# A change to a kernel

A Trainium2 kernel in raw Bass. Each change is traced through the code before it is run; then its result is given, and at the end why.

## The inputs

From the reference program:

~~~python
D_MODEL = 1024
BATCH = 1
SEQ = 512
DEPTH = 4
N_MIXERS = 3
EPS = 1e-6
N_GLA = (DEPTH + 2) // 3
N_SGU = (DEPTH + 1) // 3
N_FOX = DEPTH // 3
GLA_HEADS = 4
GLA_DK = D_MODEL // (2 * GLA_HEADS)
GLA_DV = D_MODEL // GLA_HEADS
GLA_KD = GLA_HEADS * GLA_DK
GLA_VD = GLA_HEADS * GLA_DV
GLA_RANK = 16
GLA_NORMALIZER = 16.0
GLA_CHUNK = 64
GLA_IN = 2 * GLA_KD + 2 * GLA_VD + GLA_RANK
SGU_WIDTH = D_MODEL
SGU_GROUPS = 4
SGU_GDIM = SGU_WIDTH // SGU_GROUPS
SGU_CHUNK = 128
SGU_IN = 3 * SGU_WIDTH
FOX_HEADS = 16
FOX_DH = 64
FOX_AD = FOX_HEADS * FOX_DH
FOX_BLOCK = 128
FOX_IN = 4 * FOX_AD + FOX_HEADS
FORGET_BIAS_INIT = 2.0
DEPTH_2 = 2
N_MIXERS_2 = 2
NEG_INF = -1e30
MIX_WIDTH = D_MODEL
TOK_WIDTH = 3 * MIX_WIDTH // 4
MEM_WIDTH = MIX_WIDTH // 4
DILATED_GROUPS = ((128, 1), (512, 4), (2048, 16))
ATT_HEAD_DIM = 64
ATT_HEADS = TOK_WIDTH // ATT_HEAD_DIM
HEADS_PER_GROUP = ATT_HEADS // len(DILATED_GROUPS)
BAND_BLOCK = 64
REL_BUCKETS = 32
REL_MAX_DIST = 1024
def setup_inputs(seed=0):
    out = dict(first_inputs(seed))
    for name, value in second_inputs(seed + 1).items():
        if name != "x":
            out[name + "_2"] = value
    return out
def setup_inputs(seed=0):
    import zlib
    import numpy as np
    out = dict(_drawn_inputs(seed))
    spreads = {}
    factors = {'fox_b_f': 75.176, 'dn_out_norm_2': 19.72, 'fox_g_q': 3.718, 'fox_g_k': 3.915}
    for name, (base, spread) in spreads.items():
        noise = np.random.default_rng([zlib.crc32(name.encode()), seed]).standard_normal(out[name].shape)
        drawn = base * np.exp(spread * noise) if base else spread * noise
        out[name] = jnp.asarray(drawn.astype(out[name].dtype))
    for name, factor in factors.items():
        out[name] = (out[name] * factor).astype(out[name].dtype)
    return out
~~~

## The kernel

This version passes the check below. Parts that the changes do not touch are left out, as marked.

~~~python
from contextlib import ExitStack
import concourse.bass as bass
from concourse import mybir
F32 = mybir.dt.float32
F32R = mybir.dt.float32r
I8 = mybir.dt.int8
ALU = mybir.AluOpType
ACT = mybir.ActivationFunctionType
AX = mybir.AxisListType.X
P = 128
S = 512
TT = S // P
D = 1024
KT = D // P
BW = 512
CK = 2
NS = 6
# ... lines 18 to 20 left out
GH, GDK, GDV = 4, 128, 256
GRANK = 16
LEVELS = [1, 2, 4, 8, 16, 32, 64]
SG, SGD = 4, 256
FH, FD = 16, 64
AH, AHG = 12, 4
DILS = (1, 4, 16)
HALF = 64
NBUCKET, MAXDIST = 32, 1024
MH, MD, ML = 4, 64, 256
NH = 6
# ... lines 32 to 39 left out
def program(nc, io, out):
    ctx = ExitStack()
    with ctx:
        def sb(name, shape, dt=F32):
            return ctx.enter_context(nc.sbuf_tensor(name, shape, dt))
        def sem(name):
            return ctx.enter_context(nc.semaphore(name))
        def sig(prefix, names):
            return Group(**{n: sem(f"{prefix}_{n}") for n in names.split()})
        PS = ctx.enter_context(nc.psum_tensor("PS", [P, 8, 512], F32))
        x = sb("x", [P, TT, D])
        with nc.sbuf_tensor("hT_a", [P, KT, S], F32) as hT_a, nc.sbuf_tensor("hT_b", [P, KT, S], F32) as hT_b:
            pass
        hT_hi = sb("hT_hi", [P, KT, S], F32R)
        hT_lo = sb("hT_lo", [P, KT, S], F32R)
        with nc.sbuf_tensor("w_raw", [P, NS, CK, BW], F32) as w_raw:
# ... lines 56 to 68 left out
        stat = sb("stat", [P, 64])
        tmp = sb("tmp", [P, D])
        ajunk = sb("ajunk", [P, BW])
        hf = tmp[:].rearrange("p (a s) -> p a s", a=2)
# ... lines 73 to 76 left out
        w_lodone = sem("w_lodone")
        w_used = sem("w_used")
        ps_evac = sem("ps_evac")
# ... lines 80 to 85 left out
        def then_dve(ins):
            own["dve"] += 1
            ins.then_inc(dve_own, 1)
            nc.vector.wait_ge(dve_own, own["dve"])
        def then_act(ins):
            own["act"] += 1
            ins.then_inc(act_own, 1)
            nc.scalar.wait_ge(act_own, own["act"])
# ... lines 94 to 105 left out
        def add_block(w, pieces, halves=False):
            kt = w.shape[0] // P
            first = len(chunks)
# ... lines 109 to 117 left out
        def add_out(w):
            nk = w.shape[0] // (P * CK)
            wk = w.rearrange("(k p) n -> p k n", p=P)
            ob = Group(first=len(chunks), body=[], win=[[], []], nk=nk)
# ... lines 122 to 131 left out
        def bank_set(b):
            return 4 * b.half
# ... lines 134 to 147 left out
        def act_feed(upto):
            for n in range(fed.act, min(upto + 1, len(chunks))):
                m = width(n)
                nc.scalar.wait_ge(w_landed[n % NS], landed_at[n])
                if n >= NS:
                    nc.scalar.wait_ge(w_used, n - NS + 1)
                nc.scalar.activation(w_hi[:, n % NS, :, 0:m], w_raw[:, n % NS, :, 0:m], ACT.Copy).then_inc(w_hidone, 1)
            fed.act = max(fed.act, upto + 1)
        def dve_feed(upto):
            for n in range(fed.dve, min(upto + 1, len(chunks))):
                m = width(n)
                nc.vector.wait_ge(w_hidone, n + 1)
                nc.vector.tensor_tensor(w_lo[:, n % NS, :, 0:m], w_raw[:, n % NS, :, 0:m],
                                        w_hi[:, n % NS, :, 0:m].bitcast(F32), ALU.subtract).then_inc(w_lodone, 1)
            fed.dve = max(fed.dve, upto + 1)
        def ahead(b):
            return b.last + NS - 1
# ... lines 165 to 168 left out
        def form_pass(form, n, c, k, a_hi, a_lo, start, stop):
            if form[0] == "T":
                _, bank, at = form
                w = slice(at, at + P)
                return triple(PS[:, bank, 0:a_hi.shape[2]], w_hi[:, n % NS, k, w], w_lo[:, n % NS, k, w],
                              a_hi[:, CK * c + k, :], a_lo[:, CK * c + k, :], start, stop)
            _, bank, order, t, at, m = form
            w = slice(at, at + m)
            return triple(PS[:, bank, 0:m], order(a_hi[:, CK * c + k, :], t), order(a_lo[:, CK * c + k, :], t),
                          w_hi[:, n % NS, k, w], w_lo[:, n % NS, k, w], start, stop)
        def pe_block(b, forms, a_hi, a_lo, act_ready=None):
            if b.before:
                nc.tensor.wait_ge(ps_evac, b.before.ev)
            for c in range(b.n):
                n = b.first + c
                nc.tensor.wait_ge(w_lodone, n + 1)
                if act_ready:
                    nc.tensor.wait_ge(*act_ready[c])
                for form in forms:
                    for k in range(CK):
                        mm = form_pass(form, n, c, k, a_hi, a_lo, c == 0 and k == 0, c == b.n - 1 and k == CK - 1)
                mm.then_inc(w_used, 1)
        def T_forms(b):
            return [("T", bank_set(b) + j, j * P) for j in range(4)]
        def natural_tile(a, t):
            return a[:, t * P:(t + 1) * P]
        def tok_forms(b, m=BW, at=0):
            return [("tok", bank_set(b) + t, natural_tile, t, at, m) for t in range(TT)]
# ... lines 197 to 234 left out
        NVEC = sum(m for _, m in vec_src)
        def vcol(name, at=0, n=KT):
            return vcols[:, vec[name] + at:vec[name] + at + n]
        vec_landed = sem("vec_landed")
        x_landed = sem("x_landed")
        consts = sem("consts")
        vecT_done = sem("vecT_done")
        vcols_done = sem("vcols_done")
# ... lines 243 to 250 stand in the diff
            for k in range(KT // 2):
                nc.sync.dma_start(first_mod[k], w[:, 2 * k:2 * k + 2, 0:4 * BW]).then_inc(m0_landed[k], 16)
        def act_loads():
            at = 0
            for src, n in vec_src:
                nc.scalar.dma_start(vrows[at:at + n, :], src).then_inc(vec_landed, 16)
                at += n
            nc.scalar.dma_start(conv_rows, io["dn_conv_2"].rearrange("a c (r p) -> (a c r) p", p=P)).then_inc(vec_landed, 16)
            nc.scalar.dma_start(band.table[0:NBUCKET, :], io["rel_bias_2"]).then_inc(band_in, 16)
            nc.scalar.dma_start(band.tabs[:], io["rel_onehot"].rearrange("g r n -> r g n")).then_inc(band_in, 16)
        def pool_setup():
# ... lines 262 to 270 left out
            for l, s in enumerate(LEVELS):
# ... lines 272 to 274 left out
                for v, lo, hi in ((a, 0, s - 1), (c, s, 2 * s - 1)):
# ... lines 276 to 278 left out
                    last = pool.affine_select(out=v, in_=v, compare_op=ALU.is_ge, fill=0.0, base=hi,
# ... lines 280 to 296 left out
            nc.vector.tensor_copy(conv_cols, PS[:, 7, P:P + CONV * 3 * NH])
            nc.vector.tensor_copy(identr[:], ident[0:32, 0:32])
            nc.vector.tensor_copy(vcols[:, 0:NVEC], PS[:, 7, 0:NVEC]).then_inc(vcols_done, 1)
        conv_rows = ajunk[0:CONV * 3 * NH, 0:P]
        conv_cols = vrows[:, 0:CONV * 3 * NH]
        def act_setup():
            nc.scalar.wait_ge(vcols_done, 1)
            nc.scalar.activation(cond[:], vcol("c"), ACT.Silu).then_inc(cond_done, 1)
# ... lines 305 to 313 stand in the diff
        m0_used = sem("m0_used")
        m_used = sem("m_used")
        m_row = sem("m_row")
        mfin = sem("mfin")
        modc_done = sem("modc_done")
        G_done = sem("G_done")
        macc_zero = sem("macc_zero")
        NMC = MB * KT
        MS = 4
        first = ExitStack()
        mraw = first.enter_context(nc.sbuf_tensor("mraw", [P, MS, 1, BW], F32))
        macc = first.enter_context(nc.sbuf_tensor("macc", [P, 3 * D], F32))
        G = first.enter_context(nc.sbuf_tensor("G", [P, D], F32))
        def region(stack, **shapes):
            e = ExitStack()
            made = {n: e.enter_context(nc.sbuf_tensor(f"{stack}_{n}", v[0], v[1] if len(v) > 1 else F32))
                    for n, v in shapes.items()}
            e.close()
            return Group(**made)
        start = region("start", xn=([P, TT, D],), mod=([P, 4, 4 * BW],), pad=([P, 2, BW],), tabs=([NBUCKET + 1, 3, 512],),
                       rows=([AHG, 3, 512],), table=([NBUCKET + 1, AH],))
        band = start
# ... lines 336 to 373 left out
        def dve_mod(s, b):
            if b >= len(mod_columns(s)):
                return
            if b == 0:
                nc.vector.wait_ge(m_row, mod_rows(s))
            m = mod_columns(s)[b][1]
            acc = macc[:, m * BW:(m + 1) * BW]
            for k in range(KT):
                n = (s - 1) * NMC + b * KT + k
                nc.vector.wait_ge(p_landed[n % MS], 16 * (n // MS + 1))
                nc.vector.scalar_tensor_tensor(out=acc, in0=mraw[:, n % MS, 0, :], scalar=cond[:, k:k + 1], in1=acc,
                                               op0=ALU.mult, op1=ALU.add).then_inc(m_used, 1)
                nc.vector.wait_ge(m_used, n + 1)
# ... lines 387 to 400 left out
        def dve_modfin(s, banks):
            v = PS[:, banks[0], 0:4 * KT].rearrange("p (j e) -> p j e", e=2)[:, :, 0]
            nc.vector.wait_ge(mfin, s + 1)
            if s < DEPTH:
                nc.vector.tensor_copy(modc[:, s % 2, 1, :], v[:, 0:KT])
                nc.vector.scalar_tensor_tensor(out=modc[:, s % 2, 0, :], in0=v[:, KT:2 * KT], scalar=1.0,
                                               in1=vcol("pre", KT * s), op0=ALU.add, op1=ALU.mult).then_inc(modc_done, 1)
            if s >= 1:
                for j in range(2):
# ... lines 410 to 416 stand in the diff
            q.region_free = (trans.tr, TT * (m + 1))
# ... lines 418 to 426 stand in the diff
                    nc.scalar.wait_ge(q.pre.tr, q.tb + nt)
                if k >= 2:
                    nc.scalar.wait_ge(q.pre.split, q.kb + k - 1)
                nc.scalar.activation(hf[:, k % 2, 0:nt * P], PS[:, k, 0:nt * P], ACT.Identity, scale=scale[:, k:k + 1],
                                     bias=0.0).then_inc(q.pre.hf, 1)
        def pre_dve(q, a_hi, a_lo, src, nt):
            for t in range(nt):
                nc.vector.wait_ge(q.pre.sd, q.tb + t + 1)
                then_dve(nc.vector.reciprocal(q.st[:, 12 + t:13 + t], q.st[:, 8 + t:9 + t]))
                nc.vector.tensor_scalar(q.xn[:, t, :], src[:, t, :], q.st[:, 12 + t:13 + t], None, ALU.mult).then_inc(q.pre.xnd, 1)
# ... lines 437 to 449 left out
        def trans_pe(cur, nxt, L):
            t_ = nc.tensor
            n0 = TT * L
# ... lines 453 to 542 left out
                    turn(2)
                unit(0, 2, 4)
                if cur:
                    turn(3)
                unit(1, 2, 4)
                unit(2, 0, 4)
                unit(3, 0, 4)
        def trans_act(cur, nxt, L):
# ... lines 551 to 574 stand in the diff
                if n0 + t:
                    a.wait_ge(trans.sp, n0 + t)
                if t == 0 and nxt.modulated:
                    a.wait_ge(*nxt.modulated)
                for k in range(KT):
                    ins = a.activation(tmp[:, k * P:(k + 1) * P], PS[:, 2 * t + k // 4, (k % 4) * P:(k % 4 + 1) * P],
                                       ACT.Identity, scale=nxt.scale[:, k:k + 1],
                                       bias=nxt.bias[:, k:k + 1] if nxt.bias is not None else 0.0)
                ins.then_inc(trans.ev, 1)
            f = nxt.ins[0].first if nxt else None
            if not nxt:
# ... lines 586 to 611 left out
        def trans_dve(cur, nxt, L):
            v = nc.vector
            n0 = TT * L
            def post(t):
# ... lines 616 to 621 left out
                for h in range(2):
                    ins = v.scalar_tensor_tensor(out=y[:, h * BW:(h + 1) * BW], in0=PS[:, 2 * t + h, :],
# ... lines 624 to 631 left out
            def split(t):
# ... lines 633 to 656 left out
            normed(1)
            split(0)
            post(2)
            split(1)
            normed(2)
            post(3)
            dve_feed(f + 2)
            normed(3)
# ... lines 665 to 715 stand in the diff
                    mm.then_inc(q.ot, 1)
                for h, g in heads:
# ... lines 718 to 723 stand in the diff
                    for l in range(NE):
                        c = NE * g + l
                        if c >= 2:
                            pe_.wait_ge(q.cp, c - 1)
                        if l:
                            pe_.wait_ge(q.kq, c + 1)
                        for t in range(TT):
                            ts = slice(t * P, (t + 1) * P)
# ... lines 732 to 744 stand in the diff
                    mm.then_inc(q.kv, 1)
                    if g:
                        pe_.wait_ge(q.on, g)
                    pe_.wait_ge(q.cp, NE * (g + 1))
                    pe_.wait_ge(q.qx, g + 1)
                    for t in range(TT):
                        o = PS[:, 5 + t // 2, (t % 2) * GDV:(t % 2 + 1) * GDV]
                        mm = pe_.matmul(o, r.AT[:, t, :], r.v[:, t, h * GDV:(h + 1) * GDV], start=True, stop=t == 0)
                        if t:
# ... lines 754 to 795 stand in the diff
                                a.wait_ge(q.kv, g)
                            a.activation(r.KXT[:].rearrange("p t s -> p (t s)"), PS[:, 2, :], ACT.Copy).then_inc(q.kxs, 1)
# ... lines 798 to 816 stand in the diff
                    for l in range(NE):
# ... lines 818 to 823 stand in the diff
                                            bt[:, :, P - 1:P].to_broadcast([P, TT, P]), bt, ALU.subtract).then_inc(q.e, 1)
                            continue
                        s = LEVELS[l - 1]
                        ev = e.rearrange("p (n z s) -> p n z s", z=2, s=s)
                        bv = b_(h).rearrange("p (n z s) -> p n z s", z=2, s=s)
                        ref = bv[:, :, 0, s - 1:s].to_broadcast([P, S // (2 * s), s])
                        p.tensor_tensor(ev[:, :, 1, :], bv[:, :, 1, :], ref, ALU.subtract)
                        p.tensor_tensor(ev[:, :, 0, :], ref, bv[:, :, 0, :], ALU.subtract).then_inc(q.e, 1)
# ... lines 832 to 845 stand in the diff
                    then_dve(v.tensor_tensor(b_(h), b_(h), z_[:, h, :], ALU.subtract))
                    for t in range(TT):
# ... lines 848 to 853 stand in the diff
                        v.wait_ge(q.ot, g)
                    then_dve(v.reciprocal(stat[:, 52:56], stat[:, 44:48]))
                    for t in range(TT):
                        ins = v.tensor_scalar(r.o[:, t, :], PS[:, 5 + t // 2, (t % 2) * GDV:(t % 2 + 1) * GDV],
                                              stat[:, 52 + t:53 + t], None, ALU.mult)
                    ins.then_inc(q.on, 1)
                def gate(h, g):
# ... lines 861 to 870 stand in the diff
                        v.wait_ge(*((q.pe_e, c + 1) if l else (q.dg, g + 1)))
                        mask = ident[:].bitcast(mybir.dt.int32) if l == 0 else lvl[:, l - 1, :]
                        if l == 0 and g:
                            v.wait_ge(q.o, g)
                        if c:
                            v.wait_ge(q.cp, c)
                        v.copy_predicated(r.AT[:], mask.unsqueeze(1).to_broadcast([P, TT, P]),
                                          PS[:, l % 2, :].rearrange("p (t s) -> p t s", t=TT)).then_inc(q.cp, 1)
                    for l in range(NE):
                        c = NE * g + l
                        e = r.E[:, c % 2, :]
                        v.wait_ge(q.ex, c + 1)
                        if l == 0:
                            v.tensor_tensor(e, e, r.kT[:, h, :], ALU.mult).then_inc(q.kq, 1)
                            continue
                        s = LEVELS[l - 1]
                        ev = e.rearrange("p (n z s) -> p n z s", z=2, s=s)
                        for z, a in ((0, r.kT), (1, r.qT)):
                            ins = v.tensor_tensor(ev[:, :, z, :], ev[:, :, z, :],
                                                  a[:, h, :].rearrange("p (n z s) -> p n z s", z=2, s=s)[:, :, z, :], ALU.mult)
                        ins.then_inc(q.kq, 1)
                        copy_level(l - 1)
# ... lines 893 to 898 stand in the diff
                            gate(h - 1, g - 1)
                    copy_level(NE - 1)
                    v.wait_ge(q.kv, g + 1)
                    for t in range(3):
                        kv = PS[:, 3 + t // 2, (t % 2) * GDV:(t % 2 + 1) * GDV]
                        if t == 0:
                            ins = v.tensor_copy(r.St[:, 0, :], kv)
                        else:
                            ins = v.scalar_tensor_tensor(out=r.St[:, t, :], in0=r.St[:, t - 1, :], scalar=r.dec[:, t:t + 1],
# ... lines 908 to 916 stand in the diff
            q.st = stat
            norm_front(q, i)
            r = region(f"sgu{j}", v=([P, TT, D],), usT=([P, KT, S],), zt=([P, TT, S],), g=([P, D],), b=([P, D],),
                       ws=([P, SG, P],), wsT=([P, SG, P],), bs=([1, SG * P],), bn=([P, TT, 2, 6],), mv=([P, TT, 2],),
                       rs=([P, TT],))
            q.xn = region(f"sgu{j}x", xn=([P, TT, D],)).xn
            wb = project(io["sgu_w_in"][j], [2 * BW, 3 * BW, 0, BW, 4 * BW, 5 * BW])
            ob = add_out(io["sgu_w_out"][j])
            q.ins, q.ob, q.halves, q.tok = wb, ob, False, tok_forms(wb[0])
            q.modulated, q.scale, q.bias = (modc_done, i + 1), modc[:, i % 2, 0, :], modc[:, i % 2, 1, :]
            q.a_hi, q.a_lo, q.out_ready = hT_hi, hT_lo, None
            q.grow, q.g_ready = G, (G_done, i + 1)
            def load():
                for n in range(wb[0].first, wb[-1].last + 1):
                    sp_chunk(n)
                    if n == wb[0].first + NS - 1:
                        sp = nc.sync
# ... lines 934 to 1059 left out
        def fox_layer(i, j):
# ... lines 1061 to 1065 left out
            r = region(f"fox{j}", qT=([P, KT, S],), kT=([P, KT, S],), v=([P, TT, D],), szT=([P, KT, S],),
                       F=([FH, S],), FR=([P, 2, S],), cm=([P, P],), sums=([P, 4 * FH],), gains=([P, 8],),
                       st=([P, 3, 4],))
# ... lines 1069 to 1078 left out
            kinds = (4, 0, 1, 2, 3, 5, 6, 7)
            wb = project(w, [c * BW for c in kinds])
            ob = add_out(io["fox_w_out"][j])
# ... lines 1082 to 1087 left out
            def load():
                sp = nc.sync
# ... lines 1090 to 1101 left out
            def pe():
# ... lines 1103 to 1119 left out
                def scores(u):
# ... lines 1121 to 1123 left out
                    rows = slice(FD * (h % 2), FD * (h % 2) + FD)
# ... lines 1125 to 1140 left out
                def values(u):
# ... lines 1142 to 1145 left out
                    rows = slice(FD * (h % 2), FD * (h % 2) + FD)
# ... lines 1147 to 1159 left out
            def act():
                a = nc.scalar
                for n, b in zip(kinds, wb):
                    act_feed(ahead(b))
                    a.wait_ge(w_used, b.last + 1)
                    src = PS[:, bank_set(b):bank_set(b) + 4, :]
# ... lines 1166 to 1215 left out
            def dve():
# ... lines 1217 to 1234 left out
                def scale(u):
# ... lines 1236 to 1247 left out
                for u, (h, t) in enumerate(units):
# ... lines 1249 to 1251 left out
                        v.wait_ge(q.FR, h + 1)
                    if u >= 3:
                        v.wait_ge(q.pt, u - 2)
                    v.tensor_tensor_reduce(out=pb(u)[:, 0:n], in0=PS[:, u % 3, 0:n], in1=r.FR[:, h % 2, 0:n], scale=-1.0,
                                           scalar=-NEG, op0=ALU.add, op1=ALU.min, accum_out=r.st[:, u % 3, 0:1]).then_inc(q.ttr, 1)
                    if u >= 1:
                        scale(u - 1)
                scale(len(units) - 1)
# ... lines 1260 to 1266 stand in the diff
            else:
                nc.gpsimd.wait_ge(x_done, TT * DEPTH)
            nc.gpsimd.dma_start(grow.row[:], bass.AP(src.tensor, src.offset, [[0, P], [1, D]])).then_inc(grow.landed, 16)
        def mem_norm(m, raw, xn):
            q = Group(pre=mem_x, tb=2 * m, kb=KT * m, xn=xn, st=stat, raw=raw)
            return q
        NAT = lambda a, t: a[:, t * P:(t + 1) * P]
        BY4 = lambda a, t: a.rearrange("p (n r) -> p r n", r=4)[:, t, :]
        ORDER = (NAT, BY4, BY4)
        STRIDE = (1, 4, 4)
        su = sig("su", "sc ttr ex scl pt pts pv po")
        def softmax_units(units, u0, s0, p0, buf):
            Pb, PT, st = buf.P, buf.PT, buf.st
# ... lines 1280 to 1314 left out
            def act(out_view):
# ... lines 1316 to 1321 left out
                def take(w):
                    a.wait_ge(su.pv, w.u + 1)
                    dst, src = out_view(w, PS[:, 5 + w.pair % 2, :])
                    a.activation(dst, src, ACT.Copy).then_inc(su.po, 1)
# ... lines 1326 to 1337 left out
            def dve():
                v = nc.vector
                def scale(w):
# ... lines 1341 to 1356 left out
        def memory_units(r):
            units = []
            for h in range(MH):
                rows = slice(MD * (h % 2), MD * (h % 2) + MD)
                for t in range(TT):
                    s = (h * TT + t) % 4
                    units.append(Group(
                        q=r.qm[rows, h // 2, t * P:(t + 1) * P], k=r.mk[rows, h // 2, :], n=ML, bias=r.zero[:], norm=True,
                        v=[r.mv[:, k, h * MD:(h + 1) * MD] for k in range(ML // P)], rows=rows, t=t, local_pair=h // 2,
                        first=h % 2 == 0 and t == 0, last=h % 2 == 1 and t == TT - 1, g=3,
# ... lines 1367 to 1369 left out
        def att_layer(l):
# ... lines 1371 to 1385 left out
            kv = add_block(io["mem_w_kv_2"][0], [(0, 0, BW)])
            ob = add_out(io["att_w_out_2"][0])
# ... lines 1388 to 1391 left out
            def load():
                sp = nc.sync
# ... lines 1394 to 1398 left out
            for h in range(AH):
                g, hh = h // AHG, h % AHG
                rows = slice(64 * (h % 2), 64 * (h % 2) + 64)
                for t in range(TT):
# ... lines 1403 to 1411 left out
                    units.append(Group(
                        q=ORDER[g](r.qk[rows, h // 2, :], t), k=k, n=len(tiles) * P, bias=bias, norm=False,
                        v=[r.v[:, kt, h * 64:(h + 1) * 64] for kt in tiles], rows=rows, t=t, local_pair=h // 2,
                        first=h % 2 == 0 and t == 0, last=h % 2 == 1 and t == TT - 1, g=g,
# ... lines 1416 to 1418 left out
            mem = softmax_units(mu, len(units), 0, AH // 2, Group(P=r.P, PT=r.PT, st=None))
# ... lines 1420 to 1426 left out
            def pe():
                t_ = nc.tensor
                for n, b in list(enumerate(wb))[1:]:
                    s = bank_set(b)
                    if n < 3:
                        forms = T_forms(b)
                    elif n < 6:
                        forms = [("tok", s + t, ORDER[n - 3], t, 0, 256) for t in range(TT)]
                    else:
                        forms = [("T", s + j, j * P) for j in range(2)]
# ... lines 1437 to 1459 left out
            def act():
# ... lines 1461 to 1468 left out
                for n, b in enumerate(wb):
# ... lines 1470 to 1472 left out
                    if n < 3:
# ... lines 1474 to 1476 left out
                        else:
                            dst, src = evac_pair(b, 0, 4, r.qk[:, 4 * n:4 * n + 4, :])
# ... lines 1479 to 1502 left out
            def dve():
# ... lines 1504 to 1523 left out
                for g in range(3):
                    ins = v.tensor_tensor(Rn[:, g, :], Rn[:, g, :], low, ALU.subtract)
# ... lines 1526 to 1540 left out
        def ffn_layer(l, m):
# ... lines 1542 to 1549 left out
            ob = add_out(io["ffn_w_down_2"][m])
# ... lines 1551 to 1560 left out
            def act():
                a = nc.scalar
                for n, b in enumerate(wb):
# ... lines 1564 to 1567 left out
                    dst, src = evac_pair(b, 0, 2, r.sg[:])
# ... lines 1569 to 1595 left out
        def dn_layer(l):
# ... lines 1597 to 1609 left out
            r, f_, m_, d_ = overlays(
# ... lines 1611 to 1615 left out
                dict(hi=([P, KT, ML], F32R), lo=([P, KT, ML], F32R), qm=([P, 2, S],), mk=([P, 2, ML],), mv=([P, 2, ML],), zero=([P, ML],), P=([P, 3, ML],),
                     PT=([P, 2, ML],), mst=([P, 4, 4],)),
# ... lines 1618 to 1896 left out
            def dve():
# ... lines 1898 to 1900 left out
                for n, b in zip(kinds, wb):
# ... lines 1902 to 1906 left out
                    for tap in (2, 0, 1, 3, 4):
                        o = tap - CONV // 2
                        lo, hi = max(0, -o), S - max(0, o)
                        for j in range(tiles):
# ... lines 1911 to 1916 left out
                            else:
                                v.wait_ge(q.conv, step - tiles + 1)
                                ins = v.scalar_tensor_tensor(out=dst, in0=src, scalar=wc, in1=dst, op0=ALU.mult, op1=ALU.add)
# ... lines 1920 to 1944 left out
                for d in range(2):
                    ins = v.tensor_tensor(r.kd[:, :, NH * d:NH * d + NH], r.L[:, :, NH * d:NH * d + NH], r.G[:, d, :, :], ALU.subtract)
# ... lines 1947 to 1952 left out
                for h in range(NH + 1):
                    p = h % 2
                    if h < NH:
                        if h == 0:
                            v.wait_ge(q.nrm, L0 + 2 * NH)
                        for d in range(2):
                            v.wait_ge(q.gr, 2 * h + d + 1)
                            for c in range(TT):
                                ins = v.scalar_tensor_tensor(out=d_.AT[:, p, d, cs(c)], in0=PS[:, 2 + d, cs(c)],
# ... lines 1962 to 2105 left out
    arrays, io = {}, {}
# ... lines 2107 to 2109 left out
        io[name] = nc.dram_tensor(f"in_{name}", a.shape, mybir.dt.from_np(a.dtype), kind="ExternalInput").ap()
# ... lines 2111 to 2115 left out
~~~

## The check

Each version is built for the chip and then run in the instruction-level simulator with its race detector on. The run must end, and the outputs must be finite and agree with the reference within bounds. A version can fail by a data race, a semaphore race, a deadlock, NaN or inf, wrong values, a read of memory that it has not written, or a refusal by the build. The simulator fills memory that was never written with NaN and refuses most reads of bytes that still belong to an earlier tile.

## Change 1, to the kernel above

~~~diff
--- before.py
+++ after.py
@@ -243,8 +243,14 @@
         cond_done = sem("cond_done")
         band_in = sem("band_in")
         band_rows = sem("band_rows")
+        band_flat = sem("band_flat")
         band_out = sem("band_out")
         scr = [nc.dram_tensor(f"band{s}", (P, 512), F32, kind="Internal").ap() for s in range(AH)]
+        scr_rows = nc.dram_tensor("band_rows", (AH, 512), F32, kind="Internal").ap()
+        def sp_band(h):
+            if h == 0:
+                nc.sync.wait_ge(band_flat, 16)
+            nc.sync.dma_start(scr[h][:, :], bass.AP(scr_rows.tensor, h * 512, [[0, P], [1, 512]])).then_inc(band_out, 16)
         def sp_setup():
             nc.sync.dma_start(x[:], io["x"].rearrange("a (t p) d -> p (a t) d", p=P)).then_inc(x_landed, 16)
             w = io["w_mod"][0].rearrange("(k p) n -> p k n", p=P)
@@ -305,9 +311,7 @@
             nc.scalar.wait_ge(vecT_done, 2)
             nc.scalar.activation(band.rows[:], PS[0:AHG, 4:7, :], ACT.Copy).then_inc(band_rows, 1)
             nc.scalar.wait_ge(band_rows, 1)
-            for h in range(AH):
-                row = band.rows[h % AHG:h % AHG + 1, h // AHG, :]
-                nc.scalar.dma_start(scr[h][:, :].unsqueeze(0), row.unsqueeze(1).to_broadcast([1, P, 512])).then_inc(band_out, 16)
+            nc.scalar.dma_start(scr_rows.rearrange("(g h) n -> h g n", h=AHG), band.rows[:]).then_inc(band_flat, 16)
         MB = 3 * D // BW
         m0_landed = [sem(f"m0_landed{k}") for k in range(KT // 2)]
         p_landed = [sem(f"p_landed{s}") for s in range(4)]
@@ -410,7 +414,7 @@
                     g = G[:, j * BW:(j + 1) * BW]
                     ins = nc.vector.tensor_tensor(g, g, PS[:, banks[1 + j], :], ALU.mult)
                 ins.then_inc(G_done, 1)
-        trans = sig("trans", "out sq sd sx sdx xn tr ev sp")
+        trans = sig("trans", "out sd sdx xn tr ev sp")
         def norm_front(q, m):
             sides.n, sides.last = 0, [None, None]
             q.i, q.st = m, stat
@@ -418,9 +422,8 @@
         def pre_act(q, xw, scale, src, nt):
             for t in range(nt):
                 nc.scalar.wait_ge(*xw(t))
-                nc.scalar.activation(q.xn[:, t, :], src[:, t, :], ACT.Square, scale=float(D) ** -0.5,
-                                     accum_out=q.st[:, t:t + 1]).then_inc(q.pre.sq, 1)
-                nc.scalar.wait_ge(q.pre.sq, q.tb + t + 1)
+                then_act(nc.scalar.activation(q.xn[:, t, :], src[:, t, :], ACT.Square, scale=float(D) ** -0.5,
+                                              accum_out=q.st[:, t:t + 1]))
                 nc.scalar.activation(q.st[:, 8 + t:9 + t], q.st[:, t:t + 1], ACT.Sqrt, bias=eps[:]).then_inc(q.pre.sd, 1)
             for k in range(KT):
                 if k == 0:
@@ -551,24 +554,21 @@
             a = nc.scalar
             n0 = TT * L
             def squares(t):
-                n = n0 - TT + t
                 if t < TT - 1:
                     a.wait_ge(trans.out, (TT - 1) * (L - 1) + t + 1)
                 else:
                     a.wait_ge(w_used, cur.ob.last + 1)
                 junk = (nxt.xn if nxt else tail_junk)[:, t, :].rearrange("p (h c) -> p h c", h=2)
-                a.activation(junk, PS[:, 2 * t:2 * t + 2, :], ACT.Square, scale=float(D) ** -0.5,
-                             accum_out=stat[:, 16 + t:17 + t]).then_inc(trans.sq, 1)
-                a.wait_ge(trans.sq, n + 1)
+                then_act(a.activation(junk, PS[:, 2 * t:2 * t + 2, :], ACT.Square, scale=float(D) ** -0.5,
+                                      accum_out=stat[:, 16 + t:17 + t]))
                 a.activation(stat[:, 28 + t:29 + t], stat[:, 16 + t:17 + t], ACT.Sqrt, bias=eps[:]).then_inc(trans.sd, 1)
             def xsquares(t):
                 if cur:
                     a.wait_ge(x_done, n0 - TT + t + 1)
                 elif t == 0:
                     a.wait_ge(x_landed, 16)
-                a.activation(nxt.xn[:, t, :], x[:, t, :], ACT.Square, scale=float(D) ** -0.5,
-                             accum_out=stat[:, t:t + 1]).then_inc(trans.sx, 1)
-                a.wait_ge(trans.sx, n0 + t + 1)
+                then_act(a.activation(nxt.xn[:, t, :], x[:, t, :], ACT.Square, scale=float(D) ** -0.5,
+                                      accum_out=stat[:, t:t + 1]))
                 a.activation(stat[:, 8 + t:9 + t], stat[:, t:t + 1], ACT.Sqrt, bias=eps[:]).then_inc(trans.sdx, 1)
             def spread(t):
                 a.wait_ge(trans.tr, n0 + t + 1)
@@ -665,51 +665,93 @@
             dve_feed(f + 3)
             split(2)
             split(3)
-        gla_s = sig("gla", "lowTd wa2 lg lab b_done e ex kq pe_e dg cp kxs kv s o osq rstd on ot os at0 dec qx")
+        gla_s = sig("gla", "lowTd wa2 lg lab b_done e ex kq pe_e dg cp kxs kv s o rstd on ot os at0 dec qx fm fe szd")
         def gla_layer(i, j):
             q = Group(gla_s)
             norm_front(q, i)
             q.st = stat
             r = region(f"gla{j}", qT=([P, GH, S],), kT=([P, GH, S],), v=([P, TT, D],), szT=([P, KT, S],),
-                       lowT=([GRANK, S],), wa2=([GRANK, GH * GDK],), E=([P, 2, S],),
+                       b=([P, GH, S],), E=([P, 2, S],),
                        AT=([P, TT, P],), QX=([P, S],), KXT=([P, TT, P],), St=([P, 3, GDV],), o=([P, TT, GDV],),
                        dec=([P, TT],))
+            early = region(f"gla{j}e", qT=([P, GH, S],), kT=([P, GH, S],), v=([P, TT, D],), szT=([P, KT, S],),
+                           b=([P, 2, S],), lowT=([GRANK, S],), wa2=([GRANK, GH * GDK],), z=([P, GH, S],))
+            r.lowT, r.wa2 = early.lowT, early.wa2
             q.xn = region(f"gla{j}x", xn=([P, TT, D],)).xn
             w = io["gla_w_in"][j]
-            kinds = (2, 0, 1, 3, 4, 5)
+            kinds = (2, 0, 1, 4, 3, 5)
             wb = project(w, [c * BW for c in kinds])
+            V0, Q, K, Z0, V1, Z1 = wb
             ob = add_out(io["gla_w_out"][j])
             q.ins, q.ob, q.halves, q.tok = wb, ob, False, tok_forms(wb[0])
             q.modulated, q.scale, q.bias = (modc_done, i + 1), modc[:, i % 2, 0, :], modc[:, i % 2, 1, :]
-            q.a_hi, q.a_lo, q.out_ready = hT_hi, hT_lo, None
+            q.a_hi, q.a_lo, q.out_ready = hT_hi, hT_lo, lambda c: (q.os, KT * j + CK * c + CK)
             q.grow, q.g_ready = G, (G_done, i + 1)
             NE = 8
             g_small = w.rearrange("(k p) n -> p k n", p=P)[:, :, 6 * BW:6 * BW + GRANK]
             heads = [(h, GH * j + h) for h in range(GH)]
-            b_ = lambda h: hT_b[:, GH + h, :]
-            z_ = hT_a[:, GH:2 * GH, :]
+            b_ = lambda h: r.b[:, h, :]
+            z_ = early.z[:]
             LB = (7, 4, 5, 6)
+            units = [(Z0, 0), (Z0, 1), (Z0, 2), (Z0, 3), (V1, 0), (V1, 1), (V1, 2), (V1, 3), (Z1, 0), (Z1, 1), (Z1, 2), (Z1, 3)]
+            def unit_bank(u):
+                return (7, 2, 7)[u % 3]
+            def unit_made(u):
+                b, n = units[u]
+                return (w_used, b.last + 1) if n == 3 else (q.fm, 9 * j + 3 * (u // 4) + n + 1)
+            def unit_taken(u):
+                b, n = units[u]
+                return (ps_evac, b.ev) if n == 3 else (q.fe, 9 * j + 3 * (u // 4) + n + 1)
+            def szT_taken(k):
+                return unit_taken((0, 1, 2, 3, 8, 9, 10, 11)[k])
             def load():
                 small_load(2 * j, g_small, GRANK)
                 for n in range(wb[0].first, wb[-1].last + 1):
                     sp_chunk(n)
-                nc.sync.dma_start(r.wa2[:], io["gla_w_a2"][j]).then_inc(q.wa2, 16)
+                    if n == wb[0].first + NS - 1:
+                        nc.sync.wait_ge(*q.region_free)
+                        nc.sync.dma_start(r.wa2[:], io["gla_w_a2"][j]).then_inc(q.wa2, 16)
+                    if i == 0 and NS <= n < NS + AH:
+                        sp_band(n - NS)
                 for n in range(ob.first, ob.last + 1):
                     sp_chunk(n)
             def pe():
                 pe_ = nc.tensor
-                for kind, b in list(zip(kinds, wb))[1:]:
-                    pe_block(b, tok_forms(b) if kind == 3 else T_forms(b), hT_hi, hT_lo)
-                pe_.wait_ge(ps_evac, wb[-1].ev)
+                def part(b, forms, c):
+                    pe_.wait_ge(w_lodone, b.first + c + 1)
+                    for form in forms:
+                        for k in range(CK):
+                            mm = form_pass(form, b.first + c, c, k, hT_hi, hT_lo, c == 0 and k == 0, c == b.n - 1 and k == CK - 1)
+                    mm.then_inc(w_used, 1)
+                pe_block(Q, T_forms(Q), hT_hi, hT_lo)
+                pe_.wait_ge(ps_evac, V0.ev)
                 small_project(2 * j, GRANK)
+                k_forms = [T_forms(K)[f] for f in (0, 2, 3, 1)]
+                pe_.wait_ge(q.lowTd, j + 1)
+                part(K, k_forms, 0)
+                pe_.wait_ge(ps_evac, Q.ev)
                 pe_.wait_ge(q.wa2, 16 * (j + 1))
-                pe_.wait_ge(q.lowTd, j + 1)
                 for h, g in heads:
                     pe_.matmul(PS[:, LB[h], :], r.wa2[:, h * GDK:(h + 1) * GDK], r.lowT[:], start=True, stop=True).then_inc(q.lg, 1)
+                for c in range(1, K.n):
+                    part(K, k_forms, c)
+                def fill(u, s0, s1):
+                    b, n = units[u]
+                    bank = unit_bank(u)
+                    form = ("tok", bank, natural_tile, n, 0, BW) if b is V1 else ("T", bank, n * P)
+                    for s in range(s0, s1):
+                        c, k = s // CK, s % CK
+                        if k == 0 and n == 0:
+                            pe_.wait_ge(w_lodone, b.first + c + 1)
+                        mm = form_pass(form, b.first + c, c, k, hT_hi, hT_lo, s == 0, s == KT - 1)
+                        if n == 3 and k == CK - 1:
+                            mm.then_inc(w_used, 1)
+                    if n < 3 and s1 == KT:
+                        mm.then_inc(q.fm, 1)
                 def turn(g):
                     pe_.wait_ge(q.on, g + 1)
                     if g % GH:
-                        pe_.wait_ge(q.os, 2 * g)
+                        pe_.wait_ge(q.szd, 2 * g)
                     for t in range(TT):
                         for f in range(2):
                             mm = pe_.transpose(PS[:, 3 + f, t * P:(t + 1) * P], r.o[:, t, f * P:(f + 1) * P], ident[:])
@@ -718,6 +760,8 @@
                     pe_.wait_ge(q.kq, NE * g + 1)
                     if g:
                         pe_.wait_ge(q.kxs, g)
+                    if h:
+                        pe_.wait_ge(*unit_taken(3 * h - 2))
                     for t in range(TT):
                         mm = pe_.transpose(PS[:, 2, t * P:(t + 1) * P], r.E[:, 0, t * P:(t + 1) * P], ident[:])
                     mm.then_inc(q.pe_e, 1)
@@ -732,13 +776,22 @@
                             a, m = (r.kT[:, h, ts], r.qT[:, h, ts]) if l == 0 else (r.E[:, c % 2, ts], r.E[:, c % 2, ts])
                             mm = pe_.matmul(PS[:, l % 2, ts], a, m, start=True, stop=True)
                         mm.then_inc(q.pe_e if l else q.dg, 1)
+                        if l == 0:
+                            if h:
+                                pe_.wait_ge(*unit_taken(3 * h - 1))
+                            else:
+                                pe_.wait_ge(q.b_done, GH * (j + 1))
+                        if l == 3:
+                            pe_.wait_ge(q.kxs, g + 1)
+                        if l == 6:
+                            pe_.wait_ge(*unit_taken(3 * h))
+                        fill(3 * h + (0, 0, 0, 1, 1, 1, 2, 2)[l], *((0, 3), (3, 6), (6, 8), (0, 3), (3, 6), (6, 8), (0, 4), (4, 8))[l])
                         if l == 5 and h:
                             turn(g - 1)
-                    if h == 0:
-                        pe_.wait_ge(q.b_done, GH * (j + 1))
                     if g:
-                        pe_.wait_ge(q.os, 2 * g)
-                    pe_.wait_ge(q.kxs, g + 1)
+                        pe_.wait_ge(q.szd, 2 * g)
+                    if h == 2:
+                        pe_.wait_ge(*unit_taken(7))
                     for t in range(3):
                         mm = pe_.matmul(PS[:, 3 + t // 2, (t % 2) * GDV:(t % 2 + 1) * GDV], r.KXT[:, t, :],
                                         r.v[:, t, h * GDV:(h + 1) * GDV], start=True, stop=True)
@@ -754,42 +807,60 @@
                             pe_.wait_ge(q.s, 3 * g + t)
                             mm = pe_.matmul(o, r.QX[:, t * P:(t + 1) * P], r.St[:, t - 1, :], start=False, stop=True)
                     mm.then_inc(q.o, 1)
+                pe_.wait_ge(*unit_taken(10))
                 pe_mod(i + 1, (2, 0, 1))
                 turn(heads[-1][1])
                 pe_.wait_ge(G_done, i + 1)
-                pe_.wait_ge(q.os, KT * (j + 1))
+                pe_.wait_ge(q.szd, KT * (j + 1))
             def act():
                 a = nc.scalar
-                for n, b in zip(kinds, wb):
-                    act_feed(ahead(b))
-                    a.wait_ge(w_used, b.last + 1)
-                    s = bank_set(b)
-                    if n == 0:
-                        a.activation(r.qT[:], PS[:, s:s + 4, :], ACT.Copy, scale=float(GDK) ** -0.5).then_inc(ps_evac, 1)
-                    elif n == 1:
-                        a.activation(r.kT[:], PS[:, s:s + 4, :], ACT.Copy).then_inc(ps_evac, 1)
-                    elif n < 4:
-                        a.activation(r.v[:, :, (n - 2) * BW:(n - 1) * BW], PS[:, s:s + 4, :], ACT.Copy).then_inc(ps_evac, 1)
-                    else:
-                        a.activation(r.szT[:, 4 * (n - 4):4 * (n - 3), :], PS[:, s:s + 4, :], ACT.Silu).then_inc(ps_evac, 1)
+                act_feed(ahead(V0))
+                a.wait_ge(w_used, V0.last + 1)
+                a.activation(r.v[:, :, 0:BW], PS[:, 0:4, :], ACT.Copy).then_inc(ps_evac, 1)
+                act_feed(ahead(Q))
+                a.wait_ge(w_used, Q.last + 1)
+                a.activation(r.qT[:], PS[:, 4:8, :], ACT.Copy, scale=float(GDK) ** -0.5).then_inc(ps_evac, 1)
+                act_feed(ahead(Q) + 1)
+                if i == 0:
+                    a.wait_ge(band_flat, 16)
                 for h, g in heads:
                     a.wait_ge(q.lg, g + 1)
                     ins = a.activation(z_[:, h, :], PS[:, LB[h], :], ACT.Abs, bias=vcol("b_a", GH * j + h, 1))
                 then_act(ins)
                 then_act(a.activation(z_, z_, ACT.Exp, scale=-1.0))
                 a.activation(z_, z_, ACT.Ln, bias=1.0).then_inc(q.lab, 1)
+                act_feed(ahead(K))
+                a.wait_ge(w_used, K.last + 1)
+                a.activation(r.kT[:], PS[:, 0:4, :], ACT.Copy).then_inc(ps_evac, 1)
+                act_feed(ahead(K) + 1)
+                def take(u):
+                    b, n = units[u]
+                    a.wait_ge(*unit_made(u))
+                    src = PS[:, unit_bank(u), :]
+                    if b is V1:
+                        ins = a.activation(r.v[:, n, BW:2 * BW], src, ACT.Copy)
+                    else:
+                        ins = a.activation(r.szT[:, n + (4 if b is Z1 else 0), :], src, ACT.Silu)
+                    ins.then_inc(ps_evac if n == 3 else q.fe, 1)
                 def squares(g):
                     a.wait_ge(q.o, g + 1)
                     for t in range(TT):
-                        a.activation(ajunk[:, 0:GDV], PS[:, 5 + t // 2, (t % 2) * GDV:(t % 2 + 1) * GDV], ACT.Square,
-                                     scale=float(GDV) ** -0.5, accum_out=stat[:, 40 + t:41 + t]).then_inc(q.osq, 1)
-                        a.wait_ge(q.osq, TT * g + t + 1)
+                        then_act(a.activation(ajunk[:, 0:GDV], PS[:, 5 + t // 2, (t % 2) * GDV:(t % 2 + 1) * GDV], ACT.Square,
+                                              scale=float(GDV) ** -0.5, accum_out=stat[:, 40 + t:41 + t]))
                     a.activation(stat[:, 44:48], stat[:, 40:44], ACT.Sqrt, bias=eps[:]).then_inc(q.rstd, 1)
                 for h, g in heads:
                     for l in range(NE):
                         c = NE * g + l
                         a.wait_ge(q.e, c + 1)
                         a.activation(r.E[:, c % 2, :], r.E[:, c % 2, :], ACT.Exp, scale=1 / 16).then_inc(q.ex, 1)
+                        if l == 0 and h:
+                            take(3 * h - 1)
+                        if l == 5:
+                            take(3 * h)
+                        if l == 7:
+                            take(3 * h + 1)
+                        for n in feed_at(h, l):
+                            act_feed(n)
                         if l == 1:
                             a.wait_ge(q.pe_e, NE * g + 1)
                             if g:
@@ -798,19 +869,23 @@
                         if l == 2:
                             if g:
                                 a.wait_ge(q.o, g)
+                            if h == 0:
+                                a.wait_ge(q.b_done, GH * (j + 1))
                             a.activation(r.dec[:], b_(h).rearrange("p (t s) -> p t s", t=TT)[:, :, P - 1], ACT.Exp,
                                          scale=1 / 16).then_inc(q.dec, 1)
                             a.activation(r.QX[:], b_(h), ACT.Exp, scale=1 / 16).then_inc(q.dec, 1)
                         if l == 3 and h:
                             squares(g - 1)
+                take(11)
+                act_feed(ob.first + 3)
                 squares(heads[-1][1])
+                act_feed(ob.first + 5)
+            def feed_at(h, l):
+                return [Z0.first + n for n, at in enumerate([None] * 6 + [(1, 2), (1, 3), (1, 4), (1, 5), (2, 5), (2, 6), (2, 7), (3, 0)])
+                        if at == (h, l)]
             def pool():
                 p = nc.gpsimd
                 pool_mod(i + 1)
-                p.wait_ge(ps_evac, wb[-1].ev)
-                if i == 0:
-                    p.wait_ge(band_out, 16 * AH)
-                p.memset(r.AT[:], 0.0).then_inc(q.at0, 1)
                 for h, g in heads:
                     p.wait_ge(q.b_done, g + 1)
                     bt = b_(h).rearrange("p (t s) -> p t s", t=TT)
@@ -818,6 +893,11 @@
                         c = NE * g + l
                         if c >= 2:
                             p.wait_ge(q.pe_e, c - 1)
+                        if h == 0 and l == 1:
+                            p.wait_ge(q.e, NE * g + 1)
+                            p.wait_ge(q.b_done, g + 3)
+                            p.memset(r.AT[:], 0.0).then_inc(q.at0, 1)
+                            p.wait_ge(q.at0, j + 1)
                         e = r.E[:, c % 2, :]
                         if l == 0:
                             p.tensor_tensor(e.rearrange("p (t s) -> p t s", t=TT),
@@ -832,14 +912,18 @@
             def dve():
                 v = nc.vector
                 small_dve(2 * j, GRANK)
-                for m, b in enumerate(wb):
-                    dve_feed(ahead(b))
-                    if m < MB - 1:
-                        dve_mod(i + 1, m)
+                dve_mod(i + 1, 0)
+                dve_feed(ahead(V0))
+                dve_mod(i + 1, 1)
+                dve_feed(ahead(Q) - 2)
+                dve_mod(i + 1, 2)
+                dve_feed(ahead(Q))
                 v.wait_ge(small.mm, 2 * j + 1)
                 v.tensor_copy(r.lowT[:], PS[0:GRANK, 1, :]).then_inc(q.lowTd, 1)
-                dve_mod(i + 1, MB - 1)
-                v.wait_ge(q.at0, j + 1)
+                dve_feed(ahead(Q) + 1)
+                dve_mod(i + 1, 3)
+                dve_mod(i + 1, 4)
+                dve_mod(i + 1, 5)
                 v.wait_ge(q.lab, j + 1)
                 for h, g in heads:
                     then_dve(v.tensor_scalar(b_(h), PS[:, LB[h], :], vcol("b_a", GH * j + h, 1), 0.0, ALU.add, ALU.min))
@@ -848,6 +932,10 @@
                         ts = slice(t * P, (t + 1) * P)
                         ins = v.tensor_tensor_scan(b_(h)[:, ts], ones[:], b_(h)[:, ts], 0.0, ALU.mult, ALU.add)
                     ins.then_inc(q.b_done, 1)
+                dve_feed(ahead(K))
+                dve_feed(ahead(K) + 1)
+                v.wait_ge(q.at0, j + 1)
+                v.wait_ge(ps_evac, K.ev)
                 def normalise(g):
                     v.wait_ge(q.rstd, g + 1)
                     if g % GH:
@@ -861,10 +949,15 @@
                     v.wait_ge(q.ot, g + 1)
                     for f in range(2):
                         k = 2 * h + f
-                        then_dve(v.scalar_tensor_tensor(out=hf[:, f, :], in0=PS[:, 3 + f, :], scalar=vcol("g_head", KT * j + k, 1),
-                                                        in1=r.szT[:, k, :], op0=ALU.mult, op1=ALU.mult))
-                        then_dve(v.tensor_copy(hT_hi[:, k, :], hf[:, f, :]))
-                        v.tensor_tensor(hT_lo[:, k, :], hf[:, f, :], hT_hi[:, k, :].bitcast(F32), ALU.subtract).then_inc(q.os, 1)
+                        v.wait_ge(*szT_taken(k))
+                        v.scalar_tensor_tensor(out=r.szT[:, k, :], in0=PS[:, 3 + f, :], scalar=vcol("g_head", KT * j + k, 1),
+                                               in1=r.szT[:, k, :], op0=ALU.mult, op1=ALU.mult).then_inc(q.szd, 1)
+                def operand(h):
+                    v.wait_ge(w_used, Z1.last + 1)
+                    v.wait_ge(q.szd, KT * j + 2 * h + 2)
+                    for k in (2 * h, 2 * h + 1):
+                        then_dve(v.tensor_copy(hT_hi[:, k, :], r.szT[:, k, :]))
+                        v.tensor_tensor(hT_lo[:, k, :], r.szT[:, k, :], hT_hi[:, k, :].bitcast(F32), ALU.subtract).then_inc(q.os, 1)
                 for h, g in heads:
                     def copy_level(l):
                         c = NE * g + l
@@ -893,6 +986,8 @@
                         if l == 3:
                             v.wait_ge(q.dec, 2 * g + 2)
                             v.tensor_tensor(r.QX[:], r.QX[:], r.qT[:, h, :], ALU.mult).then_inc(q.qx, 1)
+                        for n in feed_at(h, l):
+                            dve_feed(n)
                         if l == 4 and h:
                             normalise(g - 1)
                         if l == 6 and h:
@@ -908,9 +1003,15 @@
                                                          in1=kv, op0=ALU.mult, op1=ALU.add)
                         ins.then_inc(q.s, 1)
                         v.wait_ge(q.s, 3 * g + t + 1)
-                normalise(heads[-1][1])
+                for h in range(GH - 1):
+                    operand(h)
+                    dve_feed(ob.first + 2 + h)
+                    if h == 1:
+                        normalise(heads[-1][1])
                 dve_modfin(i + 1, (2, 0, 1))
                 gate(*heads[-1])
+                operand(GH - 1)
+                dve_feed(ob.first + 5)
             return Group(q=q, load=load, pe=pe, act=act, pool=pool, dve=dve)
         def sgu_layer(i, j):
             q = sig(f"sgu{j}", "rows ws_in ws_masked wsT wsTd bs_in st_done us mix os lsd vn")
@@ -1260,7 +1361,7 @@
                 gate(NP - 1)
             return Group(q=q, load=load, pe=pe, act=act, pool=pool, dve=dve)
         grow = Group(landed=sem("grow_landed"))
-        mem_x = sig("mem", "landed sq sd xnd tr hf split")
+        mem_x = sig("mem", "landed sd xnd tr hf split")
         def pool_gain(l, src):
             if l > DEPTH:
                 nc.gpsimd.wait_ge(x_done, TT * l)
~~~

### Trace

1. Diff in order.
 - Band setup: new sem `band_flat`, new DRAM tensor `scr_rows` (12 x 512), `sp_band` on sync. ACT issues one DMA instead of twelve.
 - `trans.sq`, `trans.sx`, `mem.sq`, `gla.osq` go, replaced by `then_act`. `fm fe szd` are added.
 - GLA region: `b` moves out of hT_b. Overlay `early` holds lowT, wa2 and z.
 - Block order becomes V0,Q,K,Z0,V1,Z1. The last three are cut into 12 units in banks 7,2,7.
 - `load`: wa2 DMA moves earlier; band DMAs are interleaved.
 - PE: `part`, `fill`, new waits on takes. ACT: `take`, `feed_at`. Pool: AT memset moved. DVE: `gate` writes szT, `operand` writes hT, `out_ready` is set.

2. Band. Do the rows land right? The source is `band.rows` [4,3,512]; destination row g*4+h matches the old `rows[h % 4, h // 4]`. `sp_band(0)` waits `band_flat` 16, so the DRAM read follows the landed write, as the Trainium skill's DMA page demands (full count). Twelve calls at n=6..17 give 192 = 16*AH. That range starts at chunk 0 only if layer 0 owns the first chunks; the addition order is left out. The later consumer of `band_out` is also left out. The name `band_rows` is used for a sem and a DRAM tensor; nothing printed makes that a clash.

3. Semaphore count: four removed and four added (`band_flat`, fm, fe, szd), net zero. `then_act` waits on an ACT-only counter right after the accumulating op, so the Sqrt still reads a finished statistic.

4. Region bytes (KiB): start has xn 0-16, mod 16-48, pad 48-52, tabs 52-58, rows 58-64, table at 64. GLA has qT 0-8, kT 8-16, v 16-32, szT 32-48, b 48-56, E 56-60, AT 60-62, QX 62-64, KXT 64-66, St 66-69, o 69-73. Early has lowT 52-54, wa2 54-56, z 56-64.
 Does z overwrite rows under the DMA? ACT waits `band_flat` 16 when i==0 before the Abs; closed. wa2 over tabs: sync waits `region_free` = trans.tr 4, a PE increment after the band matmul. lowT over tabs: DVE waits `small.mm`, later on PE.

5. z against b, E, AT, QX. DVE writes b[2], b[3] over lowT and wa2 after `q.lab`, which follows all four `q.lg`. Pool writes E[0] over z[0] after b_done g+1. At l=1 it waits b_done g+3, covering z[1] (E[1]) and z[2] (AT). ACT writes QX over z[3] after b_done GH*(j+1). Every overlay has its wait, for j=1 too, where g=4 gives 5, 7, 8.

6. K phase banks. small_project writes bank 1 after V0.ev. K part 0 waits `lowTd`, so bank 1 has been read. lg matmuls go to 7,4,5,6 after Q.ev. K needs w_lodone 9..12; DVE runs `dve_feed(12)` before waiting small.mm. ACT's feed 13 needs w_used 8, given by Q. No cycle.

7. Units, head 0. After level 0, PE waits b_done 4, then fills bank 7 (unit 0, l=0..2). At l=3 it waits kxs g+1 and fills bank 2 (unit 1). At l=6 it waits unit_taken(0), then unit 2 into bank 7. ACT takes unit 0 at l=5, unit 1 at l=7, unit 2 at (1,0). Head 1's transposes into bank 2 wait unit_taken(1); its first fill waits unit_taken(2). fm/fe counts: units 0,1,2 give 1,2,3; 4,5,6 give 4,5,6; 8,9,10 give 7,8,9; nine per layer, matching 9*j.

8. Could chunk feeding deadlock? Layer 0: Z0 is 12..15, V1 16..19, Z1 20..23, ob 24... Unit 3 (head 1) raises w_used 13 at l=0, 14 and 15 at l=1, 16 at l=2. ACT feeds 18 at (1,2) needing 13, 19 at (1,3) needing 14, 20 at (1,4) needing 15, 21 at (1,5) needing 16. PE unit 4 needs chunk 18 at l=4 and 19 at l=5; both come earlier. Unit 7 gives 17 at (2,3), up to 20 at (2,5); feeds 22..25 at (2,5),(2,6),(2,7),(3,0) need 17..20. PE (2,7) needs w_lodone 24, from DVE (2,6), before the kq of level 7. Open.

9. r.v's second half: heads 2 and 3 read columns 512 on. PE at h==2 waits unit_taken(7) = V1.ev, taken by ACT at (2,7) from w_used 20, made at PE (2,5). Satisfied.

10. szT: gate(k) waits units 0,1,2,3,8,9,10,11. gate(2) at DVE (3,6) needs unit 9, taken at ACT (3,5). The in-place product has identical input and output patterns. Turn and kv writes to banks 3 and 4 wait `szd` 2*g; gate reads them before that count.

11. hT overwrite: `operand` waits w_used Z1.last+1, so every projection read is over, then szd KT*j+2h+2 orders the szT reads. Out chunk c waits os KT*j+2c+2, exactly its k values 2c and 2c+1. Is `out_ready` called as a function? The lines of trans_pe that use it are left out.

12. Tail. Is bank 7 (unit 11) free for the out projection? PE waits szd 8; gate k=7 waited Z1.ev; closed. pe_mod uses banks 2,0,1 after unit_taken(10) and full cp. ACT: take(11), feed 27 (w_used 22), squares, feed 29 (w_used 24). DVE feeds 26, 27, normalises after rstd, then feeds 28 after ACT's squares. DVE waits mfin after its `on` increment, and pe_mod depends on neither later gate nor operand. No cycle.

13. PSUM collisions: the Trainium skill raises an error for two engines on one bank and quadrant. Each fill is separated from its reader by fe/ps_evac, kxs or b_done, and accumulation groups in bank 7 or 2 are never doubled.

14. Weighing: the riskiest new access is Pool's AT memset and E writes over z, closed by `p.wait_ge(q.b_done, g + 1)` for E[0] and `p.wait_ge(q.b_done, g + 3)` for E[1] and AT; next is the unit 11 bank reuse, closed through szd. Residual doubt lies in the unseen `out_ready` call and `band_out` consumer. The forecast is that it passes.

Verdict before the run: it passes the check (chance of passing: 77 in 100).

### Result

The version passed the check. It also gave the right result on a Trainium2 chip.

## Why change 1 passed

A near version failed with a data race:

~~~text
PsumBankConflict: PSUM bank conflict (core 0): PE WRITE(PS) and the earlier Activation READ(PS) both use PSUM bank 2, partitions 0-31, and nothing orders them: the earlier instruction is Activation instruction #159 and engine PE is only synchronized with Activation instructions through #158.
Prior Instruction I-1932 : ACT Activation wait:S[gla_fm]>=9 out=[dt.float32@gla0_szT_set+3072:[[4096, 128], [1, 512]]] in=[dt.float32@PS_set+1024:[[4096, 128], [1, 512]], 0, 1, 0] func=ActivationFunctionType.Silu  update:S[gla_fe]++1
[cut]
~~~

From that version to this one:

~~~diff
--- before.py
+++ after.py
@@ -808,4 +808,5 @@
                             mm = pe_.matmul(o, r.QX[:, t * P:(t + 1) * P], r.St[:, t - 1, :], start=False, stop=True)
                     mm.then_inc(q.o, 1)
+                pe_.wait_ge(*unit_taken(10))
                 pe_mod(i + 1, (2, 0, 1))
                 turn(heads[-1][1])
~~~

The break that a run shows is the reuse of PSUM bank 2 at the end of the gla layer. `unit_bank(u)` is `(7, 2, 7)[u % 3]`, so unit 10 is accumulated in bank 2. `take(10)` reads it with Silu on ACT at level 7 of the last head. PE then calls `pe_mod(i + 1, (2, 0, 1))`, which writes bank 2. PE's earlier waits on `q.cp` and `q.qx` do not cover that ACT read.

`pe_.wait_ge(*unit_taken(10))` closes it. For unit 10 (Z1, n = 2) it is a wait on `q.fe` at 9*j + 3*2 + 3, that is 9 for j = 0, and the increment is attached to the Silu itself.

The near version lacks only this line. Its message names the ACT read that waits `gla_fm` >= 9 and updates `gla_fe`, with output at szT + 3072, which is slice 6 of 512 and so unit 10. It names a PE write to bank 2 as the other party; that this is a `pe_mod` write is likely, since its instruction is cut off.

The rule comes from the message and the Trainium skill's PSUM page: two engines on one bank and quadrant must be ordered. Banks 0 and 1 are covered by the full `q.cp` wait.

The trace in hindsight. Step 12 decided it: it places `pe_mod` on banks 2, 0, 1 after `unit_taken(10)` and the full cp, which is exactly the wait the near version lacks. Step 14 ranks Pool's writes over z and unit 11 ahead of it; no run shows which of these was riskier. Step 8 ends on "Open", although its counts (18 to 21 needing w_used 13 to 16, 22 to 25 needing 17 to 20) hold; the pass settles that no hang follows. Steps 2 and 11 rested on left-out lines: the chunk order, the consumer of `band_out` and the call of `out_ready`. The simulator and chip results settle those for this kernel.

To carry over. When work is interleaved through PSUM banks that a later phase also writes, check that the writing engine waits on the last reader of each bank, including the last units, whose takers no further trip of the loop waits for.
